# A change to a kernel

A Trainium2 kernel in raw Bass for eight cores. Each change is traced through the code before it is run; then its result is given, and at the end why.

## The inputs

From the reference program:

~~~python
D_MODEL = 1024
BATCH = 8
SEQ = 2048
DEPTH = 1
GRID_W = 64
CTX_LEN = 256
D_CONV = 512
CONV_K = 3
MLA_HEADS = 8
QK_NOPE = 64
QK_ROPE = 32
V_DIM = 64
D_MLA = MLA_HEADS * V_DIM
Q_LORA = 256
KV_LORA = 128
ROPE_THETA = 10000.0
Q_BLOCK = 128
N_BRANCH = 2
LN_EPS = 1e-5
RMS_EPS = 1e-6
DEEPNORM_ALPHA = (2.0 * DEPTH) ** 0.25
DEEPNORM_BETA = (8.0 * DEPTH) ** -0.25
N_IN = 4 * D_CONV + Q_LORA + KV_LORA + QK_ROPE + D_MLA + N_BRANCH * D_MODEL
def setup_inputs(seed: int = 0) -> dict:
    key = jax.random.key(seed)
    ks = jax.random.split(key, 20)
    f32 = jnp.float32
    def nrm(k, shape, s):
        return jax.random.normal(k, shape, f32) * s
    L = DEPTH
    return {
        "x": nrm(ks[0], (BATCH, SEQ, D_MODEL), 1.0),
        "c": nrm(ks[1], (BATCH, D_MODEL), 1.0),
        "ctx": nrm(ks[2], (BATCH, CTX_LEN, D_MODEL), 1.0),
        "c_ctx": nrm(ks[3], (D_MODEL,), 1.0),
        "w_ada": nrm(ks[4], (L, D_MODEL, 3 * D_MODEL), 0.5 * D_MODEL ** -0.5),
        "b_ada": nrm(ks[5], (L, 3 * D_MODEL), 0.01),
        "w_in": nrm(ks[6], (L, D_MODEL, N_IN), D_MODEL ** -0.5),
        "conv_w": nrm(ks[7], (L, CONV_K, D_CONV), CONV_K ** -0.5),
        "q_norm_g": 1.0 + nrm(ks[8], (L, Q_LORA), 0.02),
        "w_uq": nrm(ks[9], (L, Q_LORA, MLA_HEADS * (QK_NOPE + QK_ROPE)), Q_LORA ** -0.5),
        "kv_norm_g": 1.0 + nrm(ks[10], (L, KV_LORA), 0.02),
        "w_ukv": nrm(ks[11], (L, KV_LORA, MLA_HEADS * (QK_NOPE + V_DIM)), KV_LORA ** -0.5),
        "w_out_conv": nrm(ks[12], (L, D_CONV, D_MODEL), DEEPNORM_BETA * D_CONV ** -0.5),
        "w_out_mla": nrm(ks[13], (L, D_MLA, D_MODEL), DEEPNORM_BETA * D_MLA ** -0.5),
        "w_o": nrm(ks[14], (L, D_MODEL, D_MODEL), DEEPNORM_BETA * D_MODEL ** -0.5),
        "ln_g": 1.0 + nrm(ks[15], (L, D_MODEL), 0.02),
        "ln_b": nrm(ks[16], (L, D_MODEL), 0.01),
    }
~~~

## The kernel

This version passes the check below. Parts that the changes do not touch are left out, as marked.

~~~python
import numpy as np
import concourse.bass as bass
import concourse.mybir as mybir
from concourse.bass_utils import run_bass_kernel_spmd
F32 = mybir.dt.float32
BF16 = mybir.dt.bfloat16
AF = mybir.ActivationFunctionType
ALU = mybir.AluOpType
D = 1024
NTOK = 2048
NCTX = 256
NKEY = NTOK + NCTX
LN_EPS = 1e-5
RMS_EPS = 1e-6
ALPHA = 2.0 ** 0.25
SM_SCALE = 96.0 ** -0.5
KCH = [(0, 256, 0, 2)] + [(256 + 512 * n, 512, 2 + 4 * n, 4) for n in range(4)]
NQUAD, NK = 8, 144
STEPS = [(k, p) for k in range(NK) for p in range(2)]
NST = len(STEPS)
PXU = [(t, j, n) for j in range(2) for t, n in [("xc", 0), ("cc", 0), ("xc", 1), ("cc", 1), ("xc", 2), ("cc", 2),
# ... lines 22 to 40 stand in the diff
CONV_AT = {FILL_K + d: (j, d) for j in range(2) for FILL_K in
           [k for k, r in FILL_END.items() if FILLS[r] == ("cc", j, 3)] for d in range(3)}
STREAM = [("w", 0), ("w", 1), ("u", 0), ("w", 2), ("w", 3), ("u", 1), ("u", 2), ("w", 4), ("w", 5)]
STREAM += [("g", 0), ("g", 1), ("w", 6), ("g", 2), ("g", 3), ("w", 7), ("g", 4), ("g", 5), ("w", 8), ("g", 6), ("g", 7)]
STREAM += [("b", 0)] + [("w", k) for k in range(9, 15)]
_res = iter(range(32))
for _k in range(15, 24):
    STREAM += [("w", _k), ("r", next(_res)), ("r", next(_res))]
STREAM += [("r", i) for i in _res]
STREAM_AT = {item: u for u, item in enumerate(STREAM)}
PRE_D1 = STREAM_AT["w", 15]
# ... lines 52 to 58 stand in the diff
    UPS += [("v", _p - 1, kt) for kt in range(KCH[_p - 1][2], KCH[_p - 1][2] + KCH[_p - 1][3])]
    if _p in (2, 3):
        UPS += [("q", 1, h) for h in range(4 * _p - 8, 4 * _p - 4)]
UP_AT = {key: r for r, key in enumerate(UPS)}
SUMS = [(w, ci) for w, ci, _ in UPS if w in ("sk", "sq")]
UNITS = []
for _n in range(4):
    for _i in range(8):
        UNITS.append(("G", 8 * _n + _i))
        if _i % 2 and _n:
            UNITS.append(("W", 4 * (_n - 1) + _i // 2))
UNITS += [("W", t) for t in range(12, 16)]
SBUF0 = 16512
KB = 1024
def build_program():
    nc = bass.Bass("TRN2", target_bir_lowering=False)
    def din(name, shape):
        return nc.dram_tensor(name, list(shape), F32, kind="ExternalInput").ap()
# ... lines 77 to 93 left out
    sp, act, pool, pe, dve = nc.sync, nc.scalar, nc.gpsimd, nc.tensor, nc.vector
    sem = nc.alloc_semaphore
    def sb(name, at, shape, dt):
        return nc.alloc_sbuf_tensor_at(name, list(shape), dt, offset=SBUF0 + at)
# ... lines 98 to 112 left out
    s_px = sem("compressed_product")
# ... lines 114 to 118 left out
    s_ln = sem("logs_by_act")
# ... lines 120 to 127 left out
    s_cqn = sem("cqn_by_dve")
    s_uqe = sem("queries_by_dve")
    s_krl = [sem("landed_krot%d" % i) for i in range(4)]
    s_gmm = sem("gate_product")
    s_gacc = sem("gate_terms_by_dve")
    s_gbc = sem("gate_by_act")
    s_onesf = sem("fp32_ones")
    s_qk = sem("scores")
    s_exp = sem("exponentials")
    s_pv = sem("pv_product")
    s_acc = sem("sums_copied_by_dve")
    s_rec = sem("reciprocals_by_dve")
# ... lines 140 to 145 stand in the diff
    s_d1a = sem("d1_by_act")
    s_d1d = sem("d1_by_dve")
    s_gtmm = sem("gates_product")
    s_brmm = sem("branches_product")
    s_sig = sem("gates_by_act")
    s_mrg = sem("merge_by_dve")
    s_lnc = [sem("landed_ln%d" % i) for i in range(2)]
    s_xs2 = [sem("landed_xres%d" % i) for i in range(3)]
    s_ymm = sem("y_product")
    s_ya = sem("y_by_act")
# ... lines 156 to 166 left out
    ones_bf = sb("ones_bf", 512, [128, 128], BF16)
# ... lines 168 to 170 left out
    consts = sb("consts", 2 * KB + 128, [128, 8], F32)
    gate_bc = sb("gate_bc", 4 * KB, [128, D], F32)
    hxT = sb("hxT", 8 * KB, [128, 8, NTOK], BF16)
    attT = sb("attT", 40 * KB, [128, 4, NTOK], BF16)
    wst = [sb("wst%d" % i, (56 + 4 * i) * KB, [128, D], F32) for i in range(3)]
    wbf = [sb("wbf%d" % i, (68 + 2 * i) * KB, [128, D], BF16) for i in range(5)]
# ... lines 177 to 184 left out
        return k < 4 or k >= 15
    def stream_free_count(u):
        what, k = STREAM[u]
        if what in ("g", "b"):
            return s_gacc, k + 1 if what == "g" else 9
        by_act = [w == "u" or w == "w" and w_by_act(i) for w, i in STREAM[:u + 1] if w not in ("g", "b")]
        return (s_wca, sum(by_act)) if by_act[-1] else (s_wcp, len(by_act) - sum(by_act))
    def w_cast_count(k):
        return stream_free_count(STREAM_AT["w", k])
    def u_cast_count(i):
# ... lines 195 to 203 stand in the diff
    def stream_src(u):
        what, k = STREAM[u]
        if what == "w":
            return wblk_d[k]
        if what == "u":
            return wukv_d if k == 0 else wuq_d[(k - 1) * 128:k * 128, :]
        if what == "g":
            return wada_d[k * 128:(k + 1) * 128, 2048:3072]
        if what == "b":
            return badag_d
# ... lines 214 to 218 left out
    def stream_dma(u):
        if u >= 3:
            sp.wait_ge(*stream_free_count(u - 3))
        dst = wst[u % 3][0:1, :] if STREAM[u][0] == "b" else wst[u % 3][:]
        sp.dma_start(out=dst, in_=stream_src(u)).then_inc(s_wst[u % 3], 16)
    def w_cast(k):
# ... lines 225 to 229 left out
        if w_by_act(k):
            act.copy(out=wbf[k % 5][:], in_=wst[u % 3][:]).then_inc(s_wca, 1)
        else:
            pool.tensor_copy(out=wbf[k % 5][:], in_=wst[u % 3][:]).then_inc(s_wcp, 1)
# ... lines 234 to 243 left out
    wukv_bf = sb("wukv_bf", 179 * KB, [128, 1024], BF16)
    sqq = sb("sqq", 181 * KB, [128, 2, 512], BF16)
    rsq = sb("rsq", 183 * KB, [128, 512], F32)
    cqn = sb("cqn", 185 * KB, [128, 2, NTOK], BF16)
    wuq_bf = sb("wuq_bf", 193 * KB, [128, 2, 1024], BF16)
    tabq = [sb("tabq%d" % i, (197 + 4 * i) * KB, [128, 1024], F32) for i in range(2)]
    modrow = t1
    def tab_q(n, h):
        return tabq[n % 2][:, 0:512] if h % 2 else tabq[n % 2][:, 512:1024]
    def tabq_dma(n):
# ... lines 254 to 260 stand in the diff
        return 1 + 2 * n + hf
    def hx_counts(ci, kc):
        if ci == 0:
            return s_hxd, kc + 1
        if ci == 1:
            return (s_hxd, 8 + kc // 2 + 1) if kc % 2 == 0 else (s_hxp, kc // 2 + 1)
        return s_hxp, 4 + 8 * (ci - 2) + kc + 1
    def hx_cols(kc, s):
# ... lines 269 to 277 stand in the diff
        what, ci, i = key
        if what in ("sk", "sq"):
            return s_ss, SUMS.index((what, ci)) + 1
        if what == "k":
            return s_ktmm, 4 * ci + i + 1
        if what == "v":
            return s_vmm, i + 1
        return s_uqmm, 8 * (ci - 1) + i + 1
    def sync_0():
        sp.dma_start(out=small[:], in_=small_d).then_inc(s_small, 16)
        for kc in range(8):
            sp.dma_start(out=wa[kc][:], in_=wada_d[kc * 128:(kc + 1) * 128, 0:2048]).then_inc(s_wa[kc], 16)
        stream_dma(0)
        stream_dma(1)
        sp.dma_start(out=xst[0][:].rearrange("p k t -> p (k t)"),
                     in_=ctxT_d.rearrange("p k t -> p (k t)")).then_inc(s_xst[0], 16)
        stream_dma(2)
        def x_dma(n, hf):
            u = x_use(n, hf)
            if u == 3:
                sp.wait_ge(s_hxd, 8)
            elif u in (4, 5):
                sp.wait_ge(*hx_counts(1, 4 * (u - 4) + 2))
                sp.wait_ge(*hx_counts(1, 4 * (u - 4) + 3))
            elif u >= 6:
                sp.wait_ge(*hx_counts(1 + (u - 4) // 2, 4 * ((u - 4) % 2) + 3))
            sp.dma_start(out=xst[u % 3][:], in_=xT_d[n, :, 4 * hf:4 * hf + 4, :]).then_inc(s_xst[u % 3], 16)
        def tabk_dma(n):
            sp.dma_start(out=tabk[:, n, :], in_=tabk_d[n]).then_inc(s_tk[n], 16)
        def krot_dma(ci):
            k0, W = KCH[ci][0:2]
            if ci == 0:
                sp.wait_ge(s_krc, 1)
            else:
                sp.wait_ge(s_krot, ci)
            src = krot[ci % 2][64:128, :W].unsqueeze(1).to_broadcast([64, 4, W])
            sp.dma_start(out=kT[64:128, 0:8:2, k0:k0 + W], in_=src).then_inc(s_krl[ci % 2], 16)
            sp.dma_start(out=kT[0:64, 1:8:2, k0:k0 + W], in_=src).then_inc(s_krl[2 + ci % 2], 16)
# ... lines 316 to 340 left out
    def gpsimd_0():
# ... lines 342 to 346 left out
        pool.memset(consts[:, 0:1], RMS_EPS).then_inc(s_pool_const, 1)
        pool.memset(consts[:, 1:2], LN_EPS).then_inc(s_pool_const, 1)
        pool.memset(consts[:, 2:3], -0.5).then_inc(s_pool_const, 1)
        pool.memset(ones_bf[:], 1.0).then_inc(s_pool_const, 1)
# ... lines 351 to 357 left out
        def modulate(n, kc):
            u = x_use(n, kc // 4)
            shift, scale = hx_cols(kc, 0)
            pool.wait_ge(s_xst[u % 3], 16 * (u // 3 + 1))
            pool.tensor_scalar(out=hxT[:, kc, n * 512:(n + 1) * 512], in0=xst[u % 3][:, kc % 4, :], scalar1=scale,
                               scalar2=shift, op0=ALU.mult, op1=ALU.add).then_inc(s_hxp, 1)
# ... lines 364 to 382 left out
    def scalar_0():
# ... lines 384 to 392 left out
        def scale_up(i):
# ... lines 394 to 396 left out
            act.activation(out=dst, in_=wst[u % 3][:], func=AF.Copy, scale=g).then_inc(s_wca, 1)
        scale_up(0)
        def square(ci, what, dst, src):
            act.wait_ge(s_px, px_count(ci, what if what == 0 else what + 1))
            act.activation(out=dst, in_=src, func=AF.Square).then_inc(s_sq, 1)
        def rstd(what, ci, dst, width):
            i = SUMS.index((what, ci))
            act.wait_ge(s_ss, i + 1)
            if what == "sk" and ci:
                act.wait_ge(s_ckvn, ci)
            if what == "sq":
                act.wait_ge(s_cqn, 2 * (ci - 1))
            act.activation(out=dst, in_=up_bank((what, ci, 0))[:, :dst.shape[1]], func=AF.Ln, bias=consts[:, 0:1],
                           scale=1.0 / width).then_inc(s_ln, 1)
            act.wait_ge(s_ln, i + 1)
            act.activation(out=dst, in_=dst, func=AF.Exp, scale=-0.5).then_inc(s_rs, 1)
# ... lines 413 to 421 left out
        def square_keys(ci):
            W = KCH[ci][1]
# ... lines 424 to 426 left out
        def square_queries(ci, h):
            if ci >= 2:
                act.wait_ge(*up_mm_count(("sq", ci - 1, 0)))
            square(ci, 1 + h, sqq[:, h, :], bank(2 + h))
        square_keys(0)
        rstd("sk", 0, rsk[:, :NCTX], 128.0)
        w_cast(2)
        w_cast(3)
        square_keys(1)
        even_keys(0)
        rstd("sk", 1, rsk[:], 128.0)
        values(0)
        scale_up(1)
        square_queries(1, 0)
        square_queries(1, 1)
        scale_up(2)
# ... lines 443 to 455 stand in the diff
        for kc in range(8):
            pe.wait_ge(s_wa[kc], 16)
            for j in range(4):
                ins = pe.matmul(bank(7)[32 * j:32 * j + 32, :], lhsT=cs[:, kc, :], rhs=wa[kc][:, j * 512:(j + 1) * 512],
                                start=(kc == 0), stop=(kc == 7))
            ins.then_inc(s_modmm, 1)
        pe.wait_ge(s_pool_const, 3)
        pe.wait_ge(s_mod, 2)
        for b in range(4):
            ins = pe.transpose(bank(6)[:, b * 128:(b + 1) * 128], modrow[:, b * 128:(b + 1) * 128], ident[:])
        ins.then_inc(s_modtp, 1)
        def compressed(ci, what):
            W = KCH[ci][1]
            pe.wait_ge(*w_cast_count(what))
            if ci:
                if what == 0:
                    pe.wait_ge(s_ckvn, ci)
                elif what == 1 and ci == 1:
                    pe.wait_ge(s_krc, 1)
                elif what == 1:
                    pe.wait_ge(s_t12, 2 * (ci - 1))
                elif ci >= 2:
                    pe.wait_ge(s_cqn, 2 * (ci - 2) + what - 1)
            for kc in range(8):
                if what == 0:
                    pe.wait_ge(*hx_counts(ci, kc))
                rhs = hcT[:, kc, :] if ci == 0 else hxT[:, kc, (ci - 1) * 512:ci * 512]
                ins = pe.matmul(bank(what)[:, :W], lhsT=wbf[what][:, kc * 128:(kc + 1) * 128], rhs=rhs, start=(kc == 0),
                                stop=(kc == 7))
            ins.then_inc(s_px, 1)
        def ring_free(key):
# ... lines 487 to 490 left out
            if what in ("sk", "sq"):
                pe.wait_ge(s_ln, SUMS.index((what, ci)) + 1)
            elif what == "k":
                pe.wait_ge(s_kte, 4 * ci + i + 1)
                pe.wait_ge(s_kto, 4 * ci + i + 1)
            elif what == "v":
# ... lines 497 to 499 left out
        def sum_keys(ci):
            W = KCH[ci][1]
# ... lines 502 to 505 left out
            pe.matmul(up_bank(key)[:, :W], lhsT=ones_bf[:], rhs=sqk[:, :W], start=True, stop=True).then_inc(s_ss, 1)
        def sum_queries(ci):
            key = ("sq", ci, 0)
            ring_free(key)
            pe.wait_ge(s_sq, sq_count(ci, 2))
            pe.matmul(up_bank(key), lhsT=ones_bf[:], rhs=sqq[:, 0, :], start=True, stop=False)
            pe.matmul(up_bank(key), lhsT=ones_bf[:], rhs=sqq[:, 1, :], start=False, stop=True).then_inc(s_ss, 1)
        def keys(ci):
            W = KCH[ci][1]
# ... lines 515 to 527 left out
        def queries(ci, heads):
            pe.wait_ge(*u_cast_count(2))
            pe.wait_ge(s_cqn, 2 * ci)
            for h in heads:
                key = ("q", ci, h)
                ring_free(key)
                for k in range(2):
                    ins = pe.matmul(up_bank(key), lhsT=wuq_bf[:, k, h * 128:(h + 1) * 128], rhs=cqn[:, k, 0:512],
                                    start=(k == 0), stop=(k == 1))
                ins.then_inc(s_uqmm, 1)
        compressed(0, 0)
        compressed(0, 1)
        sum_keys(0)
        compressed(1, 0)
        keys(0)
        compressed(1, 1)
        sum_keys(1)
        values(0)
        compressed(1, 2)
        compressed(1, 3)
# ... lines 548 to 563 stand in the diff
        dve.tensor_scalar_add(out=bada_sb.rearrange("p (b j s) -> p b j s", b=4, j=4)[:, :, 2:4, :],
                              in0=bada_sb.rearrange("p (b j s) -> p b j s", b=4, j=4)[:, :, 2:4, :],
                              scalar1=1.0).then_inc(s_mod, 1)
        dve.wait_ge(s_modmm, 8)
        dve.tensor_copy(out=modrow[:], in_=bank(7)).then_inc(s_mod, 1)
        dve.wait_ge(s_modtp, 1)
        dve.wait_ge(s_mod, 1)
        dve.tensor_tensor(out=mod[:].rearrange("p (b j s) -> p b j s", b=4, j=4),
                          in0=bank(6).rearrange("p (b j t) -> p b j t", b=4, j=4)[:, :, :, 0:2],
                          in1=bada_sb.rearrange("p (b j s) -> p b j s", b=4, j=4), op=ALU.add).then_inc(s_mod, 1)
        dve.wait_ge(s_mod, 3)
        dve.wait_ge(s_xst[0], 16)
        for kc in range(8):
            shift, scale = hx_cols(kc, 1)
            dve.tensor_scalar(out=hcT[:, kc, :],
                              in0=xst[0][:].rearrange("p k t -> p (k t)")[:, kc * NCTX:(kc + 1) * NCTX], scalar1=scale,
                              scalar2=shift, op0=ALU.mult, op1=ALU.add).then_inc(s_hxd, 1)
        for kc in range(0, 8, 2):
            u = x_use(0, kc // 4)
            shift, scale = hx_cols(kc, 0)
            dve.wait_ge(s_xst[u % 3], 16 * (u // 3 + 1))
            dve.tensor_scalar(out=hxT[:, kc, 0:512], in0=xst[u % 3][:, kc % 4, :], scalar1=scale, scalar2=shift,
                              op0=ALU.mult, op1=ALU.add).then_inc(s_hxd, 1)
        def norm_keys(ci):
            W = KCH[ci][1]
            dve.wait_ge(s_rs, SUMS.index(("sk", ci)) + 1)
            if ci >= 2:
                dve.wait_ge(s_vmm, KCH[ci - 2][2] + KCH[ci - 2][3])
            dve.tensor_tensor(out=ckvn[ci % 2][:, :W], in0=bank(0)[:, :W], in1=rsk[:, :W], op=ALU.mult).then_inc(s_ckvn, 1)
        def norm_queries(ci):
            dve.wait_ge(s_rs, SUMS.index(("sq", ci)) + 1)
            for h in range(2):
                dve.tensor_tensor(out=cqn[:, h, (ci - 1) * 512:ci * 512], in0=bank(2 + h), in1=rsq[:], op=ALU.mult).then_inc(s_cqn, 1)
# ... lines 597 to 602 left out
        def rotary_terms(ci):
            n = ci - 1
            dve.wait_ge(s_px, px_count(ci, 1))
# ... lines 606 to 608 left out
            dve.tensor_tensor(out=t1[64:128, :], in0=bank(1)[64:128, :], in1=tabk[64:128, n, :],
                              op=ALU.mult).then_inc(s_t12, 1)
            dve.tensor_tensor(out=t2[64:128, :], in0=bank(1)[0:64, :], in1=tabk[0:64, n, :],
                              op=ALU.mult).then_inc(s_t12, 1)
        def queries(heads):
            dve.wait_ge(s_pool_const, 11)
            dve.wait_ge(s_tq[0], 32)
            for h in heads:
                dve.wait_ge(s_uqmm, h + 1)
                dve.tensor_tensor(out=qT[:, 0, h, :], in0=up_bank(("q", 1, h)), in1=tab_q(0, h),
                                  op=ALU.mult).then_inc(s_uqe, 1)
        dve.wait_ge(s_px, 2)
        dve.tensor_copy(out=krot[0][64:128, 0:NCTX], in_=bank(1)[64:128, 0:NCTX]).then_inc(s_krc, 1)
        norm_keys(0)
        odd_keys(0)
        rotary_terms(1)
        norm_keys(1)
# ... lines 626 to 645 stand in the diff
            stream_dma(at)
        tabq_dma(3)
        for at in range(STREAM_AT["w", 9], PRE_D1):
            stream_dma(at)
    def gpsimd_1():
        pool.wait_ge(s_modtp, 1)
        pool.memset(ones_f[:], 1.0).then_inc(s_onesf, 1)
        pool.wait_ge(s_hxd, 12)
        pool.wait_ge(s_hxp, 28)
        pool.memset(u[:, 0:1], 0.0).then_inc(s_u0, 1)
        pool.memset(u[:, NTOK + 1:NTOK + 2], 0.0).then_inc(s_u0, 1)
        for k in range(4, 15):
            w_cast(k)
    def scalar_1():
        for i, (k, p) in enumerate(STEPS):
            act.wait_ge(s_qk, i + 1)
# ... lines 662 to 667 stand in the diff
    def tensor_1():
        def scores(i):
            k, p = STEPS[i]
            quad, kt = divmod(k, 18)
            qc, h0 = quad // 2, 4 * (quad % 2) + 2 * p
            if i == 0:
                pe.wait_ge(s_ckvn, 5)
                pe.wait_ge(s_t12, 8)
                for r, n in ((0, 48), (1, 32), (2, 48), (3, 32)):
                    pe.wait_ge(s_krl[r], n)
# ... lines 678 to 684 stand in the diff
                if kt == 0:
                    pe.wait_ge(*((s_uqe, h0 + j + 1) if qc == 0 else fill_used(("q", qc, h0 + j))))
                for m in range(0, 128, 32):
                    ins = pe.matmul(Sps[i % 2][m:m + 32, j * 512:(j + 1) * 512],
                                    lhsT=kT[:, h0 + j, kt * 128 + m:kt * 128 + m + 32], rhs=qT[:, qc % 2, h0 + j, :],
                                    start=True, stop=True)
            ins.then_inc(s_qk, 1)
        def sums(k):
            quad, kt = divmod(k, 18)
            pe.wait_ge(s_exp, 2 * k + 2)
            for part in range(3):
                if kt == 0 and quad:
                    pe.wait_ge(s_acc, 3 * (quad - 1) + part + 1)
                for h in range(4):
                    at = (4 * (quad % 2) + h) * 64 + 32 * (part - 1)
                    lhsT = ones_bf[:, 0:32] if part == 0 else vals[:, kt, at:at + 32]
                    out = den_ps if part == 0 else num[part - 1]
                    ins = pe.matmul(out[32 * h:32 * h + 32, :], lhsT=lhsT,
                                    rhs=pt[(2 * k + h // 2) % 4][:, (h % 2) * 512:(h % 2 + 1) * 512], start=(kt == 0),
                                    stop=(kt == 17))
                ins.then_inc(s_pv, 1)
        def fill(k):
            r, c0, c1 = FILL_PARTS[k]
# ... lines 708 to 719 stand in the diff
                        w = wbf[(4 + 3 * a + ("xc", "cc", "bc").index(what)) % 5]
                        ins = pe.matmul(fill_ps[m:m + 32, :], lhsT=w[:, c * 128 + m:c * 128 + m + 32],
                                        rhs=hxT[:, c, b * 512:(b + 1) * 512], start=(c == 0), stop=(c == 7))
            if k in FILL_END:
                ins.then_inc(s_fmm, 1)
# ... lines 725 to 731 stand in the diff
                scores(2 * k + 2)
                if k in FILL_PARTS:
                    fill(k)
                scores(2 * k + 3)
            else:
                pe.wait_ge(s_exp, NST - 1)
                pe.wait_ge(s_gacc, 9)
                pe.wait_ge(s_onesf, 1)
                for hf in range(2):
                    ins = pe.matmul(bank(hf), lhsT=ones_f[:], rhs=gate_bc[:, hf * 512:(hf + 1) * 512], start=True,
                                    stop=True)
                ins.then_inc(s_gmm, 1)
            sums(k)
# ... lines 745 to 752 stand in the diff
            elif what == "xc":
                dve.tensor_copy(out=u[:, 1 + b * 512:1 + (b + 1) * 512], in_=fill_ps).then_inc(s_fe, 1)
            elif what == "cc":
                dve.wait_ge(*fill_used(("xc", a, b)))
                dve.tensor_tensor(out=u[:, 1 + b * 512:1 + (b + 1) * 512], in0=fill_ps,
                                  in1=u[:, 1 + b * 512:1 + (b + 1) * 512], op=ALU.mult).then_inc(s_fe, 1)
            else:
# ... lines 760 to 765 stand in the diff
            if g == 0:
                dve.tensor_scalar_mul(out=gate_bc[:], in0=wst[at % 3][:], scalar1=cs[:, 0, 0:1]).then_inc(s_gacc, 1)
                return
            dve.wait_ge(s_gacc, g)
            if g < 8:
                dve.scalar_tensor_tensor(out=gate_bc[:], in0=wst[at % 3][:], scalar=cs[:, g, 0:1], in1=gate_bc[:],
                                         op0=ALU.mult, op1=ALU.add).then_inc(s_gacc, 1)
            else:
                dve.tensor_tensor(out=gate_bc[0:1, :], in0=gate_bc[0:1, :], in1=wst[at % 3][0:1, :],
                                  op=ALU.add).then_inc(s_gacc, 1)
        def conv(j, t):
            if t == 0:
                dve.wait_ge(s_u0, 2)
                dve.wait_ge(*fill_used(("cc", j, 3)))
                dve.tensor_scalar_mul(out=vcv[j][:], in0=u[:, 0:NTOK], scalar1=convw_sb[:, 3 * j:3 * j + 1]).then_inc(s_cv, 1)
            else:
                dve.wait_ge(s_cv, 3 * j + t)
                dve.scalar_tensor_tensor(out=vcv[j][:], in0=u[:, t:NTOK + t], scalar=convw_sb[:, 3 * j + t:3 * j + t + 1],
                                         in1=vcv[j][:], op0=ALU.mult, op1=ALU.add).then_inc(s_cv, 1)
# ... lines 785 to 787 left out
                dve.tensor_copy(out=dst[:], in_=src).then_inc(s_acc, 1)
        def attend(quad, step):
            if step < 2:
                cols = slice(256 * step, 256 * step + 256)
                dve.wait_ge(s_acc, 3 * quad + 1)
                dve.reciprocal(out=den[:, cols], in_=den[:, cols]).then_inc(s_rec, 1)
            else:
                dve.wait_ge(s_rec, 2 * quad + 2)
                dve.wait_ge(s_acc, 3 * quad + 3)
                dve.tensor_tensor(out=attT[:, 2 * (quad % 2) + step - 2, (quad // 2) * 512:(quad // 2 + 1) * 512],
# ... lines 798 to 807 stand in the diff
                conv(*CONV_AT[k])
            if kt == 17:
                sums_out(quad)
        for step in range(4):
            attend(NQUAD - 1, step)
    def join_1(e):
        e.wait_ge(s_att, 16)
    sync_1(), gpsimd_1(), scalar_1(), tensor_1(), vector_1()
    ycv = sb("ycv", 78 * KB, [128, 4, NTOK], BF16)
    woc_bf = sb("woc_bf", 94 * KB, [128, 4, D], BF16)
# ... lines 818 to 824 left out
    def px(k, n, out):
        for kc in range(8):
            ins = pe.matmul(out, lhsT=wbf[k % 5][:, kc * 128:(kc + 1) * 128], rhs=hxT[:, kc, n * 512:(n + 1) * 512],
                            start=(kc == 0), stop=(kc == 7))
        return ins
# ... lines 830 to 844 left out
    def gpsimd_2():
        join_1(pool)
        for i in range(32):
# ... lines 848 to 854 left out
            else:
                pool.tensor_tensor(out=resident(i), in0=wst[at % 3][:], in1=gate_bc[:], op=ALU.mult).then_inc(s_wcp, 1)
    def scalar_2():
        act.preload_act_table(AF.Silu)
        for w in range(14):
            if 1 <= w < 10:
                w_cast(14 + w)
            for n in range(4):
# ... lines 863 to 870 left out
                elif w in (6, 10):
                    act.wait_ge(s_d1mm, 4 * w + n + 1)
                    if n == 0:
                        act.wait_ge(*((s_cv, 6) if w == 6 else (s_d1d, 31)))
                    act.copy(out=u[:, 1 + n * 512:1 + (n + 1) * 512], in_=dbank(4 * w + n)).then_inc(s_d1a, 1)
    def tensor_2():
        for r in range(56):
            w, n = divmod(r, 4)
            if r < 2:
                pe.wait_ge(s_exp, NST)
# ... lines 881 to 887 stand in the diff
                pe.wait_ge(s_gbc, r - 5)
            if n == 0:
                pe.wait_ge(*w_cast_count(10 + w))
            if r >= 8:
                pe.wait_ge(*d1_out_count(r - 8))
            px(10 + w, n, dbank(r)).then_inc(s_d1mm, 1)
    def vector_2():
        for c in range(4):
            for n in range(4):
                dve.wait_ge(s_d1a, 4 * c + n + 1)
                if c + n == 0:
# ... lines 899 to 905 stand in the diff
                dve.tensor_tensor(out=ycv[:, j, n * 512:(n + 1) * 512], in0=sgm[n % 2][:],
                                  in1=vcv[j][:, n * 512:(n + 1) * 512], op=ALU.mult).then_inc(s_d1d, 1)
        for j in range(2, 4):
            base = 24 + 15 * (j - 2)
            for n in range(4):
                r = 4 * (6 + 4 * (j - 2) + 1) + n
                dve.wait_ge(s_d1mm, r + 1)
                dve.wait_ge(s_d1a, 24 + 8 * (j - 2) + n + 1)
                dve.tensor_tensor(out=u[:, 1 + n * 512:1 + (n + 1) * 512], in0=dbank(r),
                                  in1=u[:, 1 + n * 512:1 + (n + 1) * 512], op=ALU.mult).then_inc(s_d1d, 1)
            dve.wait_ge(s_d1d, base + 4)
            dve.tensor_scalar_mul(out=v[:], in0=u[:, 0:NTOK], scalar1=convw_sb[:, 3 * j:3 * j + 1]).then_inc(s_d1d, 1)
            for t in (1, 2):
                dve.wait_ge(s_d1d, base + 4 + t)
                dve.scalar_tensor_tensor(out=v[:], in0=u[:, t:NTOK + t], scalar=convw_sb[:, 3 * j + t:3 * j + t + 1],
                                         in1=v[:], op0=ALU.mult, op1=ALU.add).then_inc(s_d1d, 1)
            dve.wait_ge(s_d1d, base + 7)
            for n in range(4):
                r = 4 * (6 + 4 * (j - 2) + 2) + n
                dve.wait_ge(s_d1mm, r + 1)
                dve.tensor_tensor(out=v[:, n * 512:(n + 1) * 512], in0=dbank(r), in1=v[:, n * 512:(n + 1) * 512],
                                  op=ALU.mult).then_inc(s_d1d, 1)
            for n in range(4):
                dve.wait_ge(s_d1a, 24 + 8 * (j - 2) + 4 + n + 1)
                dve.wait_ge(s_d1d, base + 7 + n + 1)
                dve.tensor_tensor(out=ycv[:, j, n * 512:(n + 1) * 512], in0=sgm[n % 2][:],
                                  in1=v[:, n * 512:(n + 1) * 512], op=ALU.mult).then_inc(s_d1d, 1)
# ... lines 933 to 947 left out
    for what, m in UNITS:
# ... lines 949 to 959 left out
    def sync_3():
        sp.wait_ge(*stream_free_count(len(STREAM) - 1))
        join_2(sp)
        sp.dma_start(out=lng[:], in_=lng_d.partition_broadcast(128)).then_inc(s_lnc[0], 16)
        sp.dma_start(out=lnb[:], in_=lnb_d.partition_broadcast(128)).then_inc(s_lnc[1], 16)
        for t in range(3):
            sp.dma_start(out=xs2[t][:], in_=x_d[t * 128:(t + 1) * 128, :]).then_inc(s_xs2[t], 16)
        for t in range(16):
            if t + 3 < 16:
                sp.wait_ge(s_yd, yd(t, 1))
                sp.dma_start(out=xs2[t % 3][:], in_=x_d[(t + 3) * 128:(t + 4) * 128, :]).then_inc(s_xs2[t % 3], 16)
            if t < 15:
                if t < 14:
                    sp.wait_ge(s_yp, 2 * t + 2 if t < 12 else 24 + t - 11)
                else:
                    sp.wait_ge(s_yz, 4)
                sp.dma_start(out=out_d[t * 128:(t + 1) * 128, :], in_=rr[t % 4][:]).then_inc(s_out[t % 4], 16)
        for hf in range(2):
            sp.wait_ge(s_yz, 6 + 2 * hf)
            sp.dma_start(out=out_d[15 * 128:16 * 128, hf * 512:(hf + 1) * 512],
                         in_=rr[3][:, hf * 512:(hf + 1) * 512]).then_inc(s_out[3], 16)
        for s in range(4):
            sp.wait_ge(s_out[s], 64 if s < 3 else 80)
    def gpsimd_3():
        pool.wait_ge(s_lnc[1], 16)
        for t in range(12):
            s = t % 4
            pool.wait_ge(s_yd, 6 * t + 5)
            pool.tensor_tensor(out=mv[s][:, 3:4], in0=mv[s][:, 2:3], in1=consts[:, 2:3], op=ALU.pow).then_inc(s_yp, 1)
# ... lines 989 to 993 left out
    def norm_tile(t):
        act.wait_ge(s_yp, 2 * t + 1)
        act.wait_ge(s_yd, 6 * t + 6)
        act.activation(out=rr[t % 4][:], in_=rr[t % 4][:], func=AF.Identity,
                       scale=mv[t % 4][:, 3:4]).then_inc(s_ya, 1)
    def scalar_3():
        join_2(act)
        act.preload_act_table(AF.Sigmoid)
        for what, m in UNITS:
# ... lines 1003 to 1012 left out
        for t in range(12, 16):
            s, k = t % 4, t - 12
            act.wait_ge(s_yd, 72 + 4 * k + 4)
            act.activation(out=mv[s][:, 2:3], in_=mv[s][:, 1:2], func=AF.Ln, bias=consts[:, 1:2]).then_inc(s_yln, 1)
            act.wait_ge(s_yln, k + 1)
            act.activation(out=mv[s][:, 3:4], in_=mv[s][:, 2:3], func=AF.Exp, scale=-0.5).then_inc(s_yrs, 1)
            act.wait_ge(s_yrs, k + 1)
            act.activation(out=mv[s][:, 2:3], in_=mv[s][:, 0:1], func=AF.Identity, scale=mv[s][:, 3:4]).then_inc(s_yn, 1)
            for cols in ((slice(0, D),) if t < 15 else (slice(0, 512), slice(512, D))):
                act.activation(out=rr[s][:, cols], in_=rr[s][:, cols], func=AF.Identity,
                               scale=mv[s][:, 3:4]).then_inc(s_yn, 1)
    def tensor_3():
# ... lines 1025 to 1029 left out
        def gates(m):
            n, i = divmod(m, 8)
            for t in range(2):
# ... lines 1033 to 1035 left out
                for kc in range(8):
                    ins = pe.matmul(gbank(m, t), lhsT=wgt[:, 2 * i + t, kc * 128:(kc + 1) * 128],
                                    rhs=hxT[:, kc, n * 512:(n + 1) * 512], start=(kc == 0), stop=(kc == 7))
                ins.then_inc(s_gtmm, 1)
        def branches(m):
            n, i = divmod(m, 8)
            for t, wb, src in ((2, woc_bf, ycv), (3, wom_bf, attT)):
                bank_free(FIRST["G", m] + t)
                for j in range(4):
                    ins = pe.matmul(gbank(m, t), lhsT=wb[:, j, i * 128:(i + 1) * 128],
                                    rhs=src[:, j, n * 512:(n + 1) * 512], start=(j == 0), stop=(j == 3))
                ins.then_inc(s_brmm, 1)
# ... lines 1048 to 1051 left out
        for what, m in UNITS:
# ... lines 1053 to 1056 left out
            else:
# ... lines 1058 to 1064 left out
                for hf in range(2):
                    for kc in range(8):
                        ins = pe.matmul(wbank(m, hf), lhsT=merged[n % 2][:, kc, (m % 4) * 128:(m % 4 + 1) * 128],
                                        rhs=wo_bf[:, kc, hf * 512:(hf + 1) * 512], start=(kc == 0), stop=(kc == 7))
                ins.then_inc(s_ymm, 1)
    def weight_last(t):
        s = t % 4
        dve.wait_ge(s_yn, 2 * (t - 12) + 2)
        dve.scalar_tensor_tensor(out=rr[s][:], in0=rr[s][:], scalar=mv[s][:, 2:3], in1=lng[:], op0=ALU.subtract,
                                 op1=ALU.mult).then_inc(s_yz, 1)
    def vector_3():
        join_2(dve)
        for what, m in UNITS:
            if what == "G":
                n, i = divmod(m, 8)
                s = m % 2
                for t, gate in ((2, sgc), (3, sgl)):
                    dve.wait_ge(s_brmm, 2 * m + t - 1)
                    dve.wait_ge(s_sig, 2 * m + t - 1)
                    dve.tensor_tensor(out=gate[s][:], in0=gbank(m, t), in1=gate[s][:], op=ALU.mult).then_inc(s_mrg, 1)
# ... lines 1085 to 1088 left out
            else:
# ... lines 1090 to 1096 left out
                dve.scalar_tensor_tensor(out=rr[s][:], in0=xs2[m % 3][:], scalar=ALPHA, in1=wtile(m)[:],
                                         op0=ALU.mult, op1=ALU.add).then_inc(s_yd, 1)
# ... lines 1099 to 1110 left out
                dve.scalar_tensor_tensor(out=rr[s][:], in0=rr[s][:], scalar=mv[s][:, 0:1], in1=lng[:],
                                         op0=ALU.subtract, op1=ALU.mult).then_inc(s_yd, 1)
        dve.wait_ge(s_yz, 3)
        dve.tensor_tensor(out=rr[2][:], in0=rr[2][:], in1=lnb[:], op=ALU.add).then_inc(s_yz, 1)
        for hf in range(2):
            cols = slice(hf * 512, (hf + 1) * 512)
            dve.wait_ge(s_yn, 8 + hf)
            dve.scalar_tensor_tensor(out=rr[3][:, cols], in0=rr[3][:, cols], scalar=mv[3][:, 2:3], in1=lng[:, cols],
                                     op0=ALU.subtract, op1=ALU.mult).then_inc(s_yz, 1)
# ... lines 1120 to 1124 left out
def _rope_tables():
# ... lines 1126 to 1132 left out
    cr, sr, cc, sc = np.cos(ar), np.sin(ar), np.cos(ac), np.sin(ac)
    C = np.concatenate([cr, cr, cc, cc], axis=1).astype(np.float32)
# ... lines 1135 to 1138 left out
def kernel(x, c, ctx, c_ctx, w_ada, b_ada, w_in, conv_w, q_norm_g, w_uq, kv_norm_g, w_ukv,
# ... lines 1140 to 1159 left out
    part = {"xc": 0, "bc": 512, "cc": 1024, "gc": 1536}
    def conv_cols(what, j):
        return w_in[:, part[what] + j * 128:part[what] + (j + 1) * 128]
    cols += [conv_cols(what, j) for j in range(2) for what in ("xc", "cc", "bc")]
# ... lines 1164 to 1166 left out
    cols += [conv_cols(what, j) for j in range(2, 4) for what in ("xc", "cc", "bc", "gc")]
# ... lines 1168 to 1188 left out
    for b in range(B):
        cc = np.stack([c[b].reshape(8, 128).T, cctx_cols], axis=2).reshape(128, 16)
        small = np.ascontiguousarray(np.concatenate([cc, bada2, convw, gq, gkv, np.zeros((128, 1), f)], axis=1))
        x_t = np.ascontiguousarray(x[b].reshape(4, 512, 8, 128).transpose(0, 3, 2, 1))
        ctx_t = np.ascontiguousarray(ctx[b].reshape(NCTX, 8, 128).transpose(2, 1, 0))
        in_maps.append({
# ... lines 1195 to 1198 left out
    res = run_bass_kernel_spmd(nc, in_maps, core_ids=list(range(B)))
    out = np.stack([np.asarray(r["out"], f) for r in res.results], axis=0)
    return out
~~~

## The check

Each version is built for the chip and then run in the instruction-level simulator with its race detector on. The run must end, and the outputs must be finite and agree with the reference within bounds. A version can fail by a data race, a semaphore race, a deadlock, NaN or inf, wrong values, a read of memory that it has not written, or a refusal by the build. The simulator fills memory that was never written with NaN and refuses most reads of bytes that still belong to an earlier tile. The race detector takes semaphore waits and drains, with what follows from them, as order. Queue order serves between TensorE's matmuls and transposes, except in the row-tile case below; on another engine it does not order a compute instruction's write after an earlier compute instruction's read, whatever the distance. It also counts as data races, when nothing orders them, two engines on one PSUM bank and 32-partition quadrant, reads included; two matmuls from different row tiles of one tiling mode into one bank and quadrant; and two Pool instructions in which different Q7 cores both read or both write the same 16 partitions, the cores being counted from each operand's start partition. A wait on an engine's compute instruction covers its earlier compute instructions. Most reads of SBUF or PSUM bytes last written under another tensor's name are refused, padding included.

## Change 1, to the kernel above

~~~diff
--- before.py
+++ after.py
@@ -22,19 +22,28 @@
                                                 ("xc", 3), ("cc", 3), ("bc", 0), ("bc", 1), ("bc", 2), ("bc", 3)]]
 FILLS, FILL_PARTS, FILL_END = [], {}, {}
 _px = iter(PXU)
-for _q in range(NQUAD):
-    _heads = [("q", _q // 2 + 1, 4 * (_q % 2) + i) for i in range(4)] if _q < 6 else []
-    _units = [next(_px) for _ in range(3 if _q < 6 else 4 if _q == 6 else 2)]
-    if _heads:
-        _units = [_heads[0], _units[0], _heads[1], _units[1], _heads[2], _units[2], _heads[3]]
-    _k = 18 * _q + 2
-    for _u in _units:
-        _parts = 2 if _u[0] == "q" else 8
-        for _c in range(0, _parts, 2):
-            FILL_PARTS[_k] = (len(FILLS), _c, _c + 2)
+_order = []
+for _n in (2, 3):
+    _h = 4 * _n - 8
+    _order += [("q", 1, _h), ("cq", _n, 0), ("q", 1, _h + 1), ("cq", _n, 1), ("q", 1, _h + 2), ("sq", _n, 0),
+               ("q", 1, _h + 3), next(_px)]
+for _n in (2, 3):
+    for _h in range(8):
+        _order += [next(_px), ("q", _n, _h)]
+_order += list(_px)
+_k = 1
+for _u in _order:
+    _parts = 2 if _u[0] in ("q", "sq") else 8
+    for _c in range(0, _parts, 2):
+        if _k % 18 == 0 and _k < 120:
             _k += 1
-        FILL_END[_k - 1] = len(FILLS)
-        FILLS.append(_u)
+        FILL_PARTS[_k] = (len(FILLS), _c, _c + 2)
+        _k += 1
+    FILL_END[_k - 1] = len(FILLS)
+    FILLS.append(_u)
+FILL_BY_DVE = [sum(unit[0] != "sq" for unit in FILLS[:r + 1]) for r in range(len(FILLS))]
+ROOT_AT = {2 * k + 3: FILLS[r][1] for k, r in FILL_END.items() if FILLS[r][0] == "sq"}
+NORM_AT = {k + 2: FILLS[r][1] for k, r in FILL_END.items() if FILLS[r][0] == "sq"}
 FILL_AT = {unit: r for r, unit in enumerate(FILLS)}
 GATE_AT = {18 * q + k: 4 * q + i for q in range(2) for i, k in enumerate((4, 8, 11, 15))}
 GATE_AT[40] = 8
@@ -52,7 +61,7 @@
 UPS = [("sk", 0, 0)]
 for _p in range(1, 6):
     UPS += [("k", _p - 1, c) for c in range(4)]
-    if _p >= 2:
+    if _p in (2, 3):
         UPS.append(("sq", _p - 1, 0))
     if _p < 5:
         UPS.append(("sk", _p, 0))
@@ -140,6 +149,10 @@
     s_att = sem("att_by_dve")
     s_fmm = sem("fill_product")
     s_fe = sem("fill_by_dve")
+    s_fsq = sem("late_squares_by_dve")
+    s_fln = sem("late_logs_by_act")
+    s_frs = sem("late_rstd_by_act")
+    s_fcq = sem("late_cqn_by_dve")
     s_cv = sem("early_conv_by_dve")
     s_u0 = sem("u_ends")
     s_d1mm = sem("d1_product")
@@ -195,9 +208,17 @@
         return stream_free_count(STREAM_AT["u", i])
     def r_cast_count(i):
         return stream_free_count(STREAM_AT["r", i])
+    def px_count_sem(k):
+        return s_px, 13 + k
+    def fill_free(r, product=False):
+        if product:
+            return s_fmm, r + 1
+        if FILLS[r][0] == "sq":
+            return s_fln, FILLS[r][1] - 1
+        return s_fe, FILL_BY_DVE[r]
     def w_used_count(k):
         if k < 4:
-            return s_px, 15 + k
+            return px_count_sem(k) if k < 2 else fill_free(FILL_AT["cq", 3, k - 2], True)
         if k < 10:
             return s_fmm, FILL_AT[("xc", "cc", "bc")[(k - 4) % 3], (k - 4) // 3, 3] + 1
         return s_d1mm, 4 * (k - 10) + 4
@@ -254,7 +275,7 @@
         if n == 2:
             sp.wait_ge(s_uqe, 8)
         elif n == 3:
-            sp.wait_ge(s_fe, FILL_AT["q", 1, 7] + 1)
+            sp.wait_ge(*fill_free(FILL_AT["q", 1, 7]))
         sp.dma_start(out=tabq[n % 2][0:64, 0:512], in_=tabq_d[n]).then_inc(s_tq[n], 16)
         sp.dma_start(out=tabq[n % 2][64:128, 512:1024], in_=tabq_d[n]).then_inc(s_tq[n], 16)
     def x_use(n, hf):
@@ -269,9 +290,9 @@
         at = (kc % 4) * 8 + (kc // 4) * 2 + s
         return mod[:, at:at + 1], mod[:, at + 4:at + 5]
     def px_count(ci, what):
-        return what + 1 if ci == 0 else 2 + 4 * (ci - 1) + what + 1
+        return (0, 2, 6, 10, 12)[ci] + what + 1
     def sq_count(ci, what):
-        return 1 if ci == 0 else 2 + 3 * (ci - 1) + what
+        return (1, 2, 5, 8, 9)[ci] + what
     def up_bank(key):
         return bank(4 + UP_AT[key] % 4)
     def up_mm_count(key):
@@ -443,13 +464,14 @@
         for ci in range(2, 5):
             square_keys(ci)
             even_keys(ci - 1)
-            rstd("sq", ci - 1, rsq[:], 256.0)
+            if ci < 4:
+                rstd("sq", ci - 1, rsq[:], 256.0)
             rstd("sk", ci, rsk[:], 128.0)
             values(ci - 1)
-            square_queries(ci, 0)
-            square_queries(ci, 1)
+            if ci == 2:
+                square_queries(ci, 0)
+                square_queries(ci, 1)
         even_keys(4)
-        rstd("sq", 4, rsq[:], 256.0)
         values(4)
     def tensor_0():
         pe.wait_ge(s_cs, 1)
@@ -548,16 +570,18 @@
         for ci in range(2, 5):
             compressed(ci, 0)
             keys(ci - 1)
-            sum_queries(ci - 1)
+            if ci < 4:
+                sum_queries(ci - 1)
             compressed(ci, 1)
             sum_keys(ci)
             values(ci - 1)
-            compressed(ci, 2)
+            if ci == 2:
+                compressed(ci, 2)
             if ci < 4:
                 queries(1, range(4 * ci - 8, 4 * ci - 4))
-            compressed(ci, 3)
+            if ci == 2:
+                compressed(ci, 3)
         keys(4)
-        sum_queries(4)
         values(4)
     def vector_0():
         dve.wait_ge(s_small, 16)
@@ -626,20 +650,23 @@
         for ci in range(2, 5):
             odd_keys(ci - 1)
             rotary_terms(ci)
-            norm_queries(ci - 1)
+            if ci < 4:
+                norm_queries(ci - 1)
             norm_keys(ci)
             if ci < 4:
                 queries(range(4 * ci - 8, 4 * ci - 4))
         odd_keys(4)
-        norm_queries(4)
     sync_0(), gpsimd_0(), scalar_0(), tensor_0(), vector_0()
     pt = [sb("pt%d" % i, (173 + 2 * i) * KB, [128, 1024], BF16) for i in range(4)]
     den = sb("den", 181 * KB, [128, 512], F32)
     att_f = [sb("att_f%d" % i, at * KB, [128, 512], F32) for i, at in enumerate((183, 205))]
+    cq_f = [sb("cq_f%d" % i, (156 + 2 * i) * KB, [128, 512], F32) for i in range(2)]
+    sq_f = [sb("sq_f%d" % i, (160 + i) * KB, [128, 512], BF16) for i in range(2)]
+    rs_f = sb("rs_f", 162 * KB, [128, 512], F32)
     ones_f = sb("ones_f", 0, [128, 128], F32)
     Sps, num, den_ps, fill_ps = P[0:2], (bank(4), bank(5)), bank(6), bank(7)
     def fill_used(unit):
-        return s_fe, FILL_AT[unit] + 1
+        return fill_free(FILL_AT[unit])
     def sync_1():
         tabq_dma(2)
         for at in range(10, STREAM_AT["w", 9]):
@@ -662,6 +689,15 @@
             if k >= 2:
                 act.wait_ge(s_pv, 3 * (k - 1))
             act.activation(out=pt[i % 4][:], in_=Sps[i % 2][:], func=AF.Exp, scale=SM_SCALE).then_inc(s_exp, 1)
+            if i in ROOT_AT:
+                n = ROOT_AT[i]
+                act.wait_ge(s_fmm, FILL_AT["sq", n, 0] + 1)
+                if n == 3:
+                    act.wait_ge(s_fcq, 2)
+                act.activation(out=rs_f[:], in_=fill_ps, func=AF.Ln, bias=consts[:, 0:1],
+                               scale=1.0 / 256.0).then_inc(s_fln, 1)
+                act.wait_ge(s_fln, n - 1)
+                act.activation(out=rs_f[:], in_=rs_f[:], func=AF.Exp, scale=-0.5).then_inc(s_frs, 1)
         for hf in range(2):
             act.wait_ge(s_gmm, 1)
             act.copy(out=gate_bc[:, hf * 512:(hf + 1) * 512], in_=bank(hf)).then_inc(s_gbc, 1)
@@ -678,7 +714,7 @@
                 pe.wait_ge(s_kte, 20)
                 pe.wait_ge(s_kto, 20)
             elif i == 1:
-                pe.wait_ge(s_cqn, 8)
+                pe.wait_ge(s_cqn, 4)
             else:
                 pe.wait_ge(s_exp, i - 1)
             for j in range(2):
@@ -708,12 +744,22 @@
             what, a, b = FILLS[r]
             if c0 == 0:
                 if r:
-                    pe.wait_ge(s_fe, r)
-                if what != "q":
-                    pe.wait_ge(*w_cast_count(4 + 3 * a + ("xc", "cc", "bc").index(what)))
+                    pe.wait_ge(*fill_free(r - 1))
+                if what == "sq":
+                    pe.wait_ge(s_fsq, 2 * (a - 1))
+                elif what == "q":
+                    pe.wait_ge(*((s_cqn, 4) if a == 1 else (s_fcq, 2 * (a - 1))))
+                else:
+                    pe.wait_ge(*w_cast_count(2 + b if what == "cq" else 4 + 3 * a + ("xc", "cc", "bc").index(what)))
             for c in range(c0, c1):
                 for m in range(0, 128, 32):
-                    if what == "q":
+                    if what == "sq":
+                        ins = pe.matmul(fill_ps[m:m + 32, :], lhsT=ones_bf[:, 0:32], rhs=sq_f[c][:], start=(c == 0),
+                                        stop=(c == 1))
+                    elif what == "cq":
+                        ins = pe.matmul(fill_ps[m:m + 32, :], lhsT=wbf[2 + b][:, c * 128 + m:c * 128 + m + 32],
+                                        rhs=hxT[:, c, a * 512:(a + 1) * 512], start=(c == 0), stop=(c == 7))
+                    elif what == "q":
                         ins = pe.matmul(fill_ps[m:m + 32, :], lhsT=wuq_bf[:, c, b * 128 + m:b * 128 + m + 32],
                                         rhs=cqn[:, c, a * 512:(a + 1) * 512], start=(c == 0), stop=(c == 1))
                     else:
@@ -725,7 +771,7 @@
         scores(0)
         scores(1)
         pe.wait_ge(s_uqe, 8)
-        pe.wait_ge(s_ln, 9)
+        pe.wait_ge(s_ln, 7)
         pe.wait_ge(s_vt, 18)
         for k in range(NK):
             if k + 1 < NK:
@@ -745,8 +791,16 @@
     def vector_1():
         def fill_out(r):
             what, a, b = FILLS[r]
+            if what == "sq":
+                return
             dve.wait_ge(s_fmm, r + 1)
-            if what == "q":
+            if what == "cq":
+                if a == 3:
+                    dve.wait_ge(s_fcq, 2)
+                dve.tensor_copy(out=cq_f[b][:], in_=fill_ps).then_inc(s_fe, 1)
+                dve.wait_ge(*fill_used(("cq", a, b)))
+                dve.tensor_tensor(out=sq_f[b][:], in0=cq_f[b][:], in1=cq_f[b][:], op=ALU.mult).then_inc(s_fsq, 1)
+            elif what == "q":
                 if b == 0:
                     dve.wait_ge(s_tq[a], 32)
                 dve.tensor_tensor(out=qT[:, a % 2, b, :], in0=fill_ps, in1=tab_q(a, b), op=ALU.mult).then_inc(s_fe, 1)
@@ -760,6 +814,11 @@
                 dve.wait_ge(s_cv, 3 * a + 3)
                 dve.tensor_tensor(out=vcv[a][:, b * 512:(b + 1) * 512], in0=fill_ps, in1=vcv[a][:, b * 512:(b + 1) * 512],
                                   op=ALU.mult).then_inc(s_fe, 1)
+        def late_cq(n):
+            dve.wait_ge(s_frs, n - 1)
+            for h in range(2):
+                dve.tensor_tensor(out=cqn[:, h, n * 512:(n + 1) * 512], in0=cq_f[h][:], in1=rs_f[:],
+                                  op=ALU.mult).then_inc(s_fcq, 1)
         def gate_term(g):
             at = STREAM_AT["g", g] if g < 8 else STREAM_AT["b", 0]
             dve.wait_ge(s_wst[at % 3], 16 * (at // 3 + 1))
@@ -798,10 +857,12 @@
                                   in0=att_f[step - 2][:], in1=den[:], op=ALU.mult).then_inc(s_att, 1)
         for k in range(NK):
             quad, kt = divmod(k, 18)
+            if k in FILL_END:
+                fill_out(FILL_END[k])
             if quad and kt < 4:
                 attend(quad - 1, kt)
-            if k in FILL_END:
-                fill_out(FILL_END[k])
+            if k in NORM_AT:
+                late_cq(NORM_AT[k])
             if k in GATE_AT:
                 gate_term(GATE_AT[k])
             if k in CONV_AT:
@@ -881,7 +942,7 @@
             elif r == 2:
                 pe.wait_ge(s_acc, 22)
             elif r == 3:
-                pe.wait_ge(s_fe, len(FILLS))
+                pe.wait_ge(s_fe, FILL_BY_DVE[-1])
             elif r in (4, 5):
                 pe.wait_ge(s_acc, 19 + r)
             elif r in (6, 7):
@@ -899,7 +960,7 @@
                     join_1(dve)
                 dve.tensor_tensor(out=attT[:, c, n * 512:(n + 1) * 512], in0=attT[:, c, n * 512:(n + 1) * 512],
                                   in1=sgm[n % 2][:], op=ALU.mult).then_inc(s_d1d, 1)
-        dve.wait_ge(s_fe, len(FILLS))
+        dve.wait_ge(s_fe, FILL_BY_DVE[-1])
         for j in range(2):
             for n in range(4):
                 dve.wait_ge(s_d1a, 16 + 4 * j + n + 1)
~~~

### Trace

1. Hunks in order.
- Schedule: FILLS, FILL_PARTS and FILL_END are rebuilt from `_order` with "cq" and "sq" units; FILL_BY_DVE, ROOT_AT and NORM_AT are new.
- UPS: keeps "sq" only for p 2 and 3.
- Semaphores: s_fsq, s_fln, s_frs, s_fcq are added.
- `w_used_count`: w0/w1 end at s_px 13/14, w2/w3 at the cq fills of chunk 3. `fill_free` is new.
- `tabq_dma(3)` uses fill_free. `px_count` and `sq_count` become tables.
- Phase 0 on ACT, PE and DVE loses the query work of chunks 2 and 3.
- New SBUF: cq_f (156, 158 KB), sq_f (160, 161 KB), rs_f (162 KB).
- `scalar_1` gets Ln and Exp out of bank 7. `scores(1)` waits s_cqn 4. `fill` gets cq and sq cases. s_ln falls 9 to 7.
- `fill_out`, `late_cq` and the loop order on DVE change. The final s_fe counts become FILL_BY_DVE[-1].

2. Phase 0 counts. The s_px order is (0,0),(0,1); four of ci 1; four of ci 2; two of ci 3; two of ci 4: 14 in all. The table (0,2,6,10,12) gives (4,0)=13 and (4,1)=14, and `s_px, 13 + k` names the last uses of w0 and w1. Squares: ci 1 at 2,3,4; ci 2 at 5,6,7; then 8 and 9, as (1,2,5,8,9) says. SUMS has five sk and sq 1, 2, so s_ln ends at 7. DVE's norm_queries(1) and (2) give s_cqn 4. These counts agree.

3. Number of fill units. PXU has two j with 12 entries each, 24 units; the removed code consumed 3*6+4+2 = 24 also. `_order` holds 24 "q", 4 "cq", 2 "sq" and 24 products: 2 in the first loop, 16 in the second, 6 in `list(_px)`. FILLS is 54 long and FILL_BY_DVE[-1] is 52.

4. Placement by hand from `_k = 1`. A q or sq unit takes one k, the others four.
- First group: q1,0 at 1; cq2,0 at 2-5; q1,1 at 6; cq2,1 at 7-10; q1,2 at 11; sq2 at 12; q1,3 at 13; xc 0,0 at 14-17. 18 is skipped.
- Second group: q1,4 at 19; cq3,0 at 20-23; q1,5 at 24; cq3,1 at 25-28; q1,6 at 29; sq3 at 30; q1,7 at 31; a product at 32-35. 36 is skipped.
- The 16 pairs take 80 steps from 37, with 54, 72, 90 and 108 skipped: 37 to 120. q2,0 stands at 41, q3,0 at 83, q3,7 at 120.
- The six remaining products take 24 steps: 121-124, 125-128, 129-132, 133-136, 137-140, 141-144. The guard `_k < 120` lets 126 be used.

Cross-check: 24 + 16 + 2 + 96 = 138 steps and six skips fill 1 to 144 exactly.

5. Is k = 144 reachable? `for k in range(NK)` with NK = 144 ends at 143. Further, `fill(k)` stands inside `if k + 1 < NK:`, so the last call is fill(142); at k = 143 the `else` branch makes the gate product instead. The last unit ("bc", 1, 3) has parts at 141, 142, 143 and 144. Only c 0-1 and 2-3 are issued; c 4-5 and 6-7 never are.

6. Consequence on the counts. `if k in FILL_END: ins.then_inc(s_fmm, 1)` would give the 54th increment at k = 144, which never runs, so s_fmm stops at 53. In `vector_1`, `if k in FILL_END: fill_out(FILL_END[k])` last matches at 140, so s_fe stops at 51. The waiters are:
- `pe.wait_ge(s_fe, FILL_BY_DVE[-1])` at r == 3 in tensor_2 asks for 52.
- `dve.wait_ge(s_fe, FILL_BY_DVE[-1])` in vector_2 asks for 52.
- `w_used_count(9)` gives s_fmm, 53 + 1 = 54; its likely user is the cast of w14 into the same wbf[4], whose wait line is left out.

No other printed instruction increments s_fe or s_fmm. PE stops at r = 3 on every schedule; DVE cannot pass its own wait either. The deadlock is certain, not dependent on timing.

7. Could something earlier stop the run? The sq path: DVE squares at k = 5 and 10 raise s_fsq to 2; fill(12) waits s_fsq 2 and issues two ones_bf products before `scores(27)`. ROOT_AT is {27: 2, 63: 3}. ACT runs Exp 27, then waits s_fmm and reads bank 7; fill(13) waits s_fln 1, which orders PE's next write after that read. late_cq(2) at k = 14 waits s_frs 1. No cycle here.

8. Reuse for chunk 3. The cq_f write waits `s_fcq, 2`, which follows both products reading cq_f; sq_f's earlier reader is reached through s_frs, s_fln and s_fmm. rs_f's second Ln waits s_fcq 2. The squares of `sq_f` wait for their own copy through `fill_used`. All closed.

9. Deadlines of the queries. Quad 2 starts at 36 and needs q1,0-3 (done 13); quad 3 at 54 needs q1,7 (31); quad 4 at 72 needs q2,3 (57); quad 5 at 90 needs q2,7 (78); quad 6 at 108 needs q3,3 (99); quad 7 at 126 needs q3,7 (120). Slot qT[0] is overwritten from k = 41, after quads 0-1; slot 1 from 83, after quads 2-3. PE order with s_fmm closes these.

10. Weight ring and stream. w7's slot frees with cq3,0 at k = 23, and w8's with cq3,1 at k = 28; g6, behind w8's DMA, is wanted by DVE at k = 29. No cycle appears. cc 0,3 ends at 66 and cc 1,3 at 128, so conv runs at 66-68 and 128-130, ahead of the bc fill_outs at 71 and 132.

11. The new SBUF at 156-163 KB overlaps phase-0 buffers whose lines are left out. Their last readers cannot be named from the printed code, so a race there stays possible but unproven. The operands are legal: PSUM reads have one PSUM input each, and the squares read SBUF.

12. Weighing. The fault certain on every schedule is the fill list reaching k = 144 while fills run only to 142: s_fe stays at 51 against 52. The forecast is a hang as the kernel moves into its second phase, with PE at r = 3 and DVE at its s_fe wait. A race in the unseen region is the only rival.

Verdict before the run: it deadlocks (chance of passing: 3 in 100).

### Result

The version deadlocked.

~~~text
DeadlockException: Deadlock detected!
simulate(): machine quiescent with 5 timeline(s) still parked — deadlock:
  Core 0: PL is stuck at I-1005 (EventSemaphore, just before kernel.py:254): fill_product (Sem163) is 53 and must be >= 54. Everything found on this core that adds to it has run; PE I-7486 (Matmult, kernel.py:767) is the last in program order.
  Core 0: PE is stuck at I-8237 (EventSemaphore, just before kernel.py:888): fill_by_dve (Sem164) is 51 and must be >= 52. Everything found on this core that adds to it has run; DVE I-7894 (TensorTensor, kernel.py:815) is the last in program order.
  Core 0: DVE is stuck at I-8734 (EventSemaphore, just before kernel.py:961): d1_by_act (Sem172) is 3 and must be >= 4. ACT I-8079 (Activation, kernel.py:931) would add 1, but comes 2 instructions after I-8077, where ACT is stuck; 36 more instructions would add to it.
  Core 0: ACT is stuck at I-8077 (EventSemaphore, just before kernel.py:931): d1_product (Sem171) is 3 and must be >= 4. PE I-8245 (Matmult, kernel.py:888) would add 1, but comes 8 instructions after I-8237, where PE is stuck; 52 more instructions would add to it.
  Core 0: SP is stuck at I-7923 (EventSemaphore, just before kernel.py:244): w_cast_by_pool (Sem123) is 10 and must be >= 11. PL I-1006 (TensorCopy, kernel.py:254) would add 1, but comes 1 instruction after I-1005, where PL is stuck; 32 more instructions would add to it.
~~~

## Why change 1 failed

Another version passed the same check. Against the failing version:

~~~diff
--- before.py
+++ after.py
@@ -31,11 +31,11 @@
     for _h in range(8):
         _order += [next(_px), ("q", _n, _h)]
 _order += list(_px)
-_k = 1
+_k = 0
 for _u in _order:
     _parts = 2 if _u[0] in ("q", "sq") else 8
     for _c in range(0, _parts, 2):
-        if _k % 18 == 0 and _k < 120:
+        if _k % 18 == 0 and 0 < _k < 100:
             _k += 1
         FILL_PARTS[_k] = (len(FILLS), _c, _c + 2)
         _k += 1
~~~

The packing puts a fill part where no fill is called. From `_k = 1`, the units take 138 steps (24 "q", 4 "cq" of four, 2 "sq", 24 products of four). `_k % 18 == 0 and _k < 120` skips six places (18 to 108), so they run to k = 144. `fill(k)` stands under `if k + 1 < NK:`, so 142 is its last k. ("bc", 1, 3), at 141 to 144, never reaches `ins.then_inc(s_fmm, 1)`, and its `fill_out` never runs.

Hence fill_product ends at 53 of 54 and fill_by_dve at 51 of 52, as the message says. PE parks at r == 3, so d1_product stays 3. ACT, then DVE, park behind it. Pool needs 54 for the slot of `w_used_count(9)`, and SP waits on Pool's cast.

The old schedule had the same loop bound but restarted each quad at `18 * _q + 2`; its last part was k = 135.

The repair starts at 0 and skips only below 100: 138 + 5 places are 0 to 142. Neither edit alone is enough (not run): the new guard with `_k = 1` would still reach 143, and `_k = 0` with the old guard, which skips 0 as well, would still reach 144. This is a cure: every part is issued.

The rule comes from code and message: a wait needs an increment that is issued. A chip would hang too; the Trainium skill's page on debugging hangs lists unsatisfiable semaphore waits as a usual cause.

The trace in hindsight. The cause was right too; steps 5 and 6 decided it. The recount agrees: 54 units, 138 steps, six skips, last part 144, s_fmm 53, s_fe 51.

Step 12 is false in "DVE at its s_fe wait": DVE is parked earlier, at `dve.wait_ge(s_d1a, 4 * c + n + 1)` with d1_by_act 3 of 4, because ACT waits for PE's fourth product. Its s_fe wait comes later and is never reached.

Step 6's guess of Pool's cast of w14 rested on left-out lines; the message confirms Pool waiting for 54. Step 11's doubt about 156 to 163 KB also rested on left-out lines. The passing version keeps those buffers and ran without a report, which settles it for the simulator only.

To carry over. When a change repacks work units onto loop steps, total the steps with the skipped ones, and compare the last index with the last trip that really issues the work, not with the loop length.
